# A change to a kernel

A Trainium2 kernel in Tile. Each change is traced through the code before it is run; then its result is given, and at the end why.

## The inputs

From the reference program:

~~~python
D_MODEL = 1024
BATCH = 1
SEQ = 512
DEPTH = 1
CHUNK = 64
S5_WIDTH = 512
S5_GROUP = 16
S5_GROUPS = S5_WIDTH // S5_GROUP
S5_STATE = 64
DT_MIN = 1e-3
DT_MAX = 1e-1
MLA_HEADS = 8
QK_NOPE = 64
QK_ROPE = 32
V_HEAD = 64
Q_LORA = 384
KV_LORA = 256
ROPE_THETA = 10000.0
Q_BLOCK = 128
SGU_WIDTH = 512
SGU_GROUPS = 4
SGU_CHUNK = 128
N_BRANCH = 3
BRANCH_WIDTH = 512
FF_HIDDEN = -(-8 * D_MODEL // (3 * 256)) * 256
DEEPNORM_ALPHA = (2 * DEPTH) ** 0.25
DEEPNORM_BETA = (8 * DEPTH) ** -0.25
LN_EPS = 1e-5
RMS_EPS = 1e-6
NEG_INF = -1e30
IN_WIDTHS = (S5_WIDTH, Q_LORA, KV_LORA, QK_ROPE, SGU_WIDTH, SGU_WIDTH, N_BRANCH * D_MODEL)
IN_OFFSETS = tuple(int(o) for o in np.cumsum(IN_WIDTHS)[:-1])
IN_WIDTH = sum(IN_WIDTHS)
_first_inputs = first_inputs
_narrow_inputs = first_inputs
DEPTH_2 = 2
N_MIXERS = 2
N_ATTN_LAYERS = (DEPTH_2 + 1) // 2
N_MLSTM_LAYERS = DEPTH_2 // 2
DIL_CONFIGS = ((128, 1), (512, 4), (2048, 16))
N_GROUPS = len(DIL_CONFIGS)
ATTN_HEADS = 8
def setup_inputs(seed=0):
    out = dict(first_inputs(seed))
    for name, value in second_inputs(seed + 1).items():
        if name != "x":
            out[name + "_2"] = value
    return out
def setup_inputs(seed=0):
    import zlib
    import numpy as np
    out = dict(_drawn_inputs(seed))
    spreads = {}
    factors = {'s5_b_glu': 8.0,
     'attn_norm_2': 8.0,
     'attn_w_in_2': 8.0,
     'attn_w_out_2': 8.0,
     'mlstm_norm_2': 64.0,
     'mlstm_w_in_2': 64.0,
     'mlstm_conv_w_2': 200.0,
     'mlstm_conv_b_2': 200.0,
     'mlstm_ig_bias_2': 200.0,
     'mlstm_fg_bias_2': 200.0,
     'mlstm_head_gain_2': 200.0,
     'mlstm_w_out_2': 64.0,
     'ffn_norm_2': 8.0,
     'ffn_w_in_2': 8.0,
     'ffn_w_out_2': 8.0}
    for name, (base, spread) in spreads.items():
        noise = np.random.default_rng([zlib.crc32(name.encode()), seed]).standard_normal(out[name].shape)
        drawn = base * np.exp(spread * noise) if base else spread * noise
        out[name] = jnp.asarray(drawn.astype(out[name].dtype))
    for name, factor in factors.items():
        out[name] = (out[name] * factor).astype(out[name].dtype)
    return out
~~~

## The kernel

This version passes the check below. Parts that the changes do not touch are left out, as marked.

~~~python
import math
import numpy as np
import concourse.bass as bass
import concourse.tile as tile
from concourse import mybir
from concourse.masks import make_identity
F32 = mybir.dt.float32
F32R = mybir.dt.float32r
I32 = mybir.dt.int32
AF = mybir.ActivationFunctionType
ALU = mybir.AluOpType
AX = mybir.AxisListType
P = 128
T = 512
NT = 4
D = 1024
KD = 8
FFH = 2816
NEG = -1e30
# ... lines 20 to 33 left out
class Bg:
    def __init__(self, gen, rate=1.0, delay=0.0):
        self.gen = gen
        self.delay = delay
        self.every = 1.0 / rate
        self.at = None
        self.done = False
    def one(self):
        if not self.done:
            try:
                return next(self.gen)
            except StopIteration:
                self.done = True
    def steps(self, now):
        if self.at is None:
            self.at = now + self.delay
        n = 0
        while not self.done and self.at <= now:
            n += 1
            self.at += self.every
        return n
    def hold(self, now, lag):
        if lag:
            self.at = max(self.at, now + lag)
    def finish(self):
        while not self.done:
            self.one()
# ... lines 61 to 98 left out
class Core:
# ... lines 100 to 110 left out
        self.pend = []
        self.bgs = []
# ... lines 113 to 118 left out
    def nm(self, s):
        self.n += 1
        return f"{s}_{self.n}"
    def page(self, shape=None, dt=F32, name="pg"):
        return self.pg.tile(list(shape or [P, 1024]), dt, tag="pg", name=self.nm(name))
    def split_page(self, name="hl", w=512):
        return self.page([P, 2, w], F32R, name)
    def xtile(self, name="xT"):
        return self.xp.tile([P, 4, 2, T], F32R, tag="xT", name=self.nm(name))
    def t2(self, w=512, dt=F32, name="t2"):
        return self.tp.tile([P, 520], dt, tag="t2", name=self.nm(name))[:, :w]
    def small(self, shape, dt=F32, name="s", tag=None, bufs=None):
        return self.sm.tile(list(shape), dt, tag=tag or name, name=self.nm(name), bufs=bufs)
    def ps(self, name="ps"):
        return self.pp.tile([P, 512], F32, tag="ps", name=self.nm(name), bufs=8)
    def split(self, hi, lo, src, hi_eng="act", lo_eng="dve", half=False, later=None):
        nc = self.nc
        if half:
            nc.scalar.activation(hi, src, AF.Copy, scale=0.5)
            nc.vector.scalar_tensor_tensor(lo, src, 0.5, hi.bitcast(F32), op0=ALU.mult, op1=ALU.subtract)
            return
        if hi_eng == "act":
            nc.scalar.copy(hi, src)
        elif hi_eng == "dve":
            nc.vector.tensor_copy(hi, src)
        else:
            nc.gpsimd.tensor_copy(hi, src)
        eng = nc.vector if lo_eng == "dve" else nc.gpsimd
        f = lambda: eng.tensor_tensor(lo, src, hi.bitcast(F32), op=ALU.subtract)
        if later is None:
            f()
        else:
            later.append(f)
# ... lines 152 to 160 left out
    def prefetch(self, n_raw, n_split):
        nc = self.nc
        n_raw, n_split = min(n_raw, len(self.specs)), min(n_split, len(self.specs))
        while self.i_split < n_split or self.i_raw < n_raw:
            if self.i_raw < n_raw and self.i_raw - self.i_split < self.RAW:
                srcs, kt, n, _ = self.specs[self.i_raw]
# ... lines 167 to 209 left out
        self.pend = list(evacs)
# ... lines 211 to 216 left out
        self.bgs = [b for b in self.bgs if not b.done]
    def flush(self):
        for f in self.pend:
            f()
        self.pend = []
    def linear_fm(self, lin, xT, evac):
# ... lines 223 to 240 left out
        if self.left:
# ... lines 242 to 244 left out
            for gi in range(first):
                ents = lin.groups[gi]
                ps = [self.ps("fm") for _ in ents]
                for ci, (k0, kk) in enumerate(ch):
                    hl = self.slab(lin, idx)
# ... lines 250 to 266 left out
        for gi in range(first, len(lin.groups)):
            ents = lin.groups[gi]
            ps = [self.ps("fm") for _ in ents]
            for ci, (k0, kk) in enumerate(ch):
                hl = self.slab(lin, idx)
# ... lines 272 to 281 left out
    def linear_tm(self, lin, xT, evac, tail=2, post=None):
        idx = 0
        for gi, ents in enumerate(lin.groups):
            n = sum(e[1] for e in ents)
            ps = [self.ps("tm") for _ in range(NT)]
# ... lines 287 to 334 left out
        self.bgs = [b for b in self.bgs if not b.done]
    def drain(self, *bgs):
# ... lines 337 to 339 left out
        self.bgs = [b for b in self.bgs if not b.done]
    def rsqrt(self, ms, shape, eng=None):
        eng = eng or self.nc.vector
        p, n = shape
        it = self.small([P, n], I32, "rq_i", tag=f"rq_i{n}", bufs=2)[:p]
        y = self.small([P, n], F32, "rq_y", tag=f"rq_y{n}", bufs=4)[:p]
        t = self.small([P, n], F32, "rq_t", tag=f"rq_t{n}", bufs=2)[:p]
        self.nc.vector.tensor_scalar(it, ms.bitcast(I32), 1, None, op0=ALU.logical_shift_right)
        self.nc.vector.tensor_scalar(it, it, -1, 0x5F3759DF, op0=ALU.mult, op1=ALU.add)
        cur = it.bitcast(F32)
        for _ in range(3):
            if n == 1 and eng is self.nc.vector:
                eng.scalar_tensor_tensor(t, cur, ms, cur, op0=ALU.mult, op1=ALU.mult)
            else:
                eng.tensor_tensor(t, cur, cur, op=ALU.mult)
                eng.tensor_tensor(t, t, ms, op=ALU.mult)
            eng.tensor_scalar(t, t, -0.5, 1.5, op0=ALU.mult, op1=ALU.add)
            eng.tensor_tensor(y, cur, t, op=ALU.mult)
            cur = y
        return y
    def rms_scale(self, src, width, junk):
        nc = self.nc
        ss = self.small([P, 1], F32, "ss", bufs=4)
        nc.scalar.activation(junk, src, AF.Square, accum_out=ss)
        ms = self.small([P, 1], F32, "ms", bufs=4)
        nc.vector.tensor_scalar(ms, ss, 1.0 / width, 1e-6, op0=ALU.mult, op1=ALU.add)
        return self.rsqrt(ms, (P, 1))
    def ln_stats(self, src, width):
        nc = self.nc
        nchunk = width // 512
        st = self.small([P, nchunk, 6], F32, "bst", tag=f"bst{nchunk}", bufs=4)
        for c in range(nchunk):
            nc.vector.bn_stats(st[:, c, :], src[:, c * 512 : (c + 1) * 512])
        mv = self.small([P, 2], F32, "bmv", bufs=4)
        nc.vector.bn_aggr(mv, st)
        ve = self.small([P, 1], F32, "bve", bufs=4)
        nc.vector.tensor_scalar(ve, mv[:, 1:2], 1e-5, None, op0=ALU.add)
        return mv[:, 0:1], self.rsqrt(ve, (P, 1))
    def reduce_angle(self, ang, p0, p1, n):
        nc = self.nc
        sl = slice(p0, p1)
# ... lines 381 to 383 left out
        nc.vector.tensor_scalar(k[sl, :n], k[sl, :n], MAGIC, None, op0=ALU.subtract)
# ... lines 385 to 392 left out
    def sincos(self, r, p0, p1, n, sin_out, cos_out):
        nc = self.nc
        sl = slice(p0, p1)
# ... lines 396 to 403 left out
    def bcast_row(self, row, width, name="bc", page=None):
        pg = page if page is not None else self.page(name=name)
# ... lines 406 to 410 left out
    def fm_pe(self, src, nk=KD):
# ... lines 412 to 418 left out
    def fm_split(self, pss, tiles, t, order="same", hi_eng="act"):
        for ps, x in zip(pss, tiles):
            src = ps.rearrange("p (k q) -> p k q", k=4)
            if order == "same":
                dst = [x[:, :, c, t * P : (t + 1) * P] for c in range(2)]
            elif order == "r2n":
                dst = [x[:, :, c, :].rearrange("p k (l r) -> p k l r", r=4)[:, :, :, t] for c in range(2)]
            else:
                src = ps.rearrange("p (k l r) -> p k l r", k=4, r=4)
                dst = [
                    x[:, :, c, :].rearrange("p k (r l) -> p k l r", r=4)[:, :, 32 * t : 32 * t + 32, :] for c in range(2)
                ]
            self.split(dst[0], dst[1], src, hi_eng=hi_eng)
# ... lines 432 to 443 left out
    def run(self):
# ... lines 445 to 451 left out
        ) as self.xp, tc.tile_pool(name="pg", bufs=self.NPG) as self.pg:
            with tc.manual_schedule():
                self.consts()
                self.plan_all()
                h, xT = self.block1()
                self.block2(h, xT)
    def plan_all(self):
        ins = self.ins
        L = {}
        def pair(c0, n):
            return [[(c0 + 256 * g, P), (c0 + 256 * g + P, P)] for g in range(n)]
        def fm(name, w, K, groups, kt=4, k0=0, rot=0):
            L[name] = self.plan(Lin(w, K, groups, "fm", kt, k0, rot))
        def tm(name, w, K, groups, kt=2, k0=0):
            L[name] = self.plan(Lin(w, K, groups, "tm", kt, k0))
        halves = [[(0, 512)], [(512, 512)]]
        nh = FFH // P // 2
        def ffn(name, w_in, w_out):
            for part in range(2):
                j0 = part * nh
                fm(f"{name}i{part}", w_in, D, [[((j0 + j) * P, P), (FFH + (j0 + j) * P, P)] for j in range(nh)])
                tm(f"{name}o{part}", w_out, nh * P, halves, 2, j0)
        w = ins["w_in"][0]
        tm("sgv", w, D, [[(1696, 512)]])
        fm("sgu", w, D, pair(1184, 2))
        fm("u5", w, D, pair(0, 2))
        tm("cq", w, D, [[(512, 384)]])
        tm("ckv", w, D, [[(896, 288)]])
        fm("gates", w, D, pair(2208, 12))
        fm("br2", ins["w_branch"][0, 2], 512, pair(0, 4))
        fm("glu", ins["s5_w_glu"][0], 512, pair(0, 2))
        fm("br0", ins["w_branch"][0, 0], 512, pair(0, 4))
        fm("br1", ins["w_branch"][0, 1], 512, pair(0, 4))
        tm("wo", ins["w_out"][0], D, halves)
        ffn("f1", ins["ffn_w_in"][0], ins["ffn_w_out"][0])
        w = ins["attn_w_in_2"][0]
        def head(hd):
            fm(f"qk{hd}", w, D, [[(g * 3072 + hd * P, P), (g * 3072 + 1024 + hd * P, P)] for g in range(3)], rot=32)
            tm(f"v{hd}", w, D, [[(g * 3072 + 2048 + hd * P, P) for g in range(3)]])
        self.attn_order = [0, 1, 2, 3, "a0:3", 4, 5, 6, 7, "a3:8"]
        for e in self.attn_order:
            if isinstance(e, int):
                head(e)
            else:
                h0, h1 = (int(x) for x in e[1:].split(":"))
# ... lines 497 to 504 stand in the diff
        self.L = L
    def resid(self, lin, xT, h, gain, first, post=None, stats=None, tail=2):
        nc = self.nc
        def ev(gi, t, ps):
            cs = slice(gi * 512, gi * 512 + 512)
            dst = h[t][:, cs]
            if gain is None:
                nc.vector.tensor_tensor(dst, ps, dst, op=ALU.add)
            else:
                s = self.t2(name="rs")
                nc.vector.tensor_tensor(s, ps, gain[:, cs], op=ALU.mult)
                if first:
                    nc.vector.scalar_tensor_tensor(dst, dst, f32(ALPHA), s, op0=ALU.mult, op1=ALU.add)
                else:
                    nc.vector.tensor_tensor(dst, dst, s, op=ALU.add)
            if stats:
                stats(t, gi)
        self.linear_tm(lin, xT, ev, tail, post)
    def swiglu(self, name, xT, h, gain, first, post=None, stats=None):
        nc = self.nc
        for part in range(2):
            hid = []
            def ev(gi, ps):
# ... lines 528 to 531 left out
                self.split(pg[:, 0, :], pg[:, 1, :], s)
                hid.append(pg)
            self.linear_fm(self.L[f"{name}i{part}"], xT, ev)
            self.flush()
            last = part == 1
            self.resid(
                self.L[f"{name}o{part}"], hid, h, gain, first and part == 0, post if last else None, stats if last else None
            )
            self.flush()
    def rms_post(self, h, gain_row, name, order="same", fp32_out=None):
        nc = self.nc
        g = self.bcast_row(gain_row, D, name + "g")
        ss = self.small([P, NT, 2], name="rss", bufs=2)
# ... lines 545 to 547 left out
        def stats(t, half):
            j = self.t2(name="junk")
            nc.scalar.activation(j, h[t][:, half * 512 : half * 512 + 512], AF.Square, accum_out=ss[:, t, half : half + 1])
        def el1(t):
            ms = self.small([P, 1], name="ms", bufs=4)
            nc.vector.tensor_tensor(ms, ss[:, t, 0:1], ss[:, t, 1:2], op=ALU.add)
            nc.vector.tensor_scalar(ms, ms, 1.0 / D, 1e-6, op0=ALU.mult, op1=ALU.add)
            r = self.rsqrt(ms, (P, 1))
            xn[t] = self.page(name="xn")
            for c in range(2):
                cs = slice(c * 512, c * 512 + 512)
                nc.vector.scalar_tensor_tensor(xn[t][:, cs], h[t][:, cs], r, g[:, cs], op0=ALU.mult, op1=ALU.mult)
        def pe(t):
            if not xts:
                xts.extend(self.xtile() for _ in range(2))
            pss[t] = self.fm_pe(xn[t])
        def el2(t):
            self.fm_split(pss.pop(t), xts, t, order)
        return stats, (el1, pe, el2), xts
class Block1(Core):
# ... lines 568 to 574 left out
        ps = self.ps("ct")
# ... lines 576 to 578 left out
    def first_input(self):
# ... lines 580 to 593 left out
        for k in range(KD):
# ... lines 595 to 603 left out
        xp = [self.page([P, 2, 512], name="xf") for _ in range(4)]
        xf = [xp[k // 2][:, k % 2, :] for k in range(KD)]
        for k in range(KD):
# ... lines 607 to 609 left out
            nc.scalar.copy(xf[k], ps)
        self.prefetch(self.RAW, 0)
        for k in range(KD):
# ... lines 613 to 619 left out
        ps = self.ps("adac")
        for j in range(2):
            for b in range(KD):
# ... lines 623 to 629 left out
        xts = [self.xtile("hT") for _ in range(2)]
        def scaled(k):
            if k < KD:
# ... lines 633 to 636 left out
        for k in range(KD):
            scaled(k + 1)
            self.split(xts[k // 4][:, k % 4, 0, :], xts[k // 4][:, k % 4, 1, :], xf[k])
        for _ in vec_cols:
            pass
        return xts
    def ada_gen(self, j, plus_one, dst, ahead=2, dma=None, eng=None):
# ... lines 644 to 651 left out
        def load(k):
            if k < KD:
# ... lines 654 to 731 left out
        for i, dst in enumerate((sc, sh)):
            nc.sync.dma_start(dst[0].rearrange("(b p) -> b p", p=P), z[:, i, :])
        yield
    def vec_cols(self):
        nc = self.nc
        rows = self.small([40, P], name="vrows", bufs=1)
# ... lines 738 to 744 left out
        ps = self.ps("vc")
# ... lines 746 to 835 left out
        ps = self.ps("s5t")
# ... lines 837 to 910 left out
    def s5_main(self, uf):
# ... lines 912 to 916 left out
        def rows(i):
# ... lines 918 to 1018 left out
        ps = self.ps("sgut")
# ... lines 1020 to 1025 left out
    def sgu_gen(self, sv, su):
        nc = self.nc
        gb = self.page(name="sgb")
# ... lines 1029 to 1034 left out
        mv = self.small([P, NT, 2], name="sgmv", bufs=1)
        yield
        for t in range(NT):
            st = self.small([P, 6], name="sgst", bufs=2)
# ... lines 1039 to 1042 left out
        rs = self.rsqrt(ve, (P, NT))
# ... lines 1044 to 1088 left out
    def rope_fm(self, dst, src, tab, p0, pool=True):
# ... lines 1090 to 1097 left out
        eng.tensor_tensor(dst, t[sl], sh[sl], op=ALU.add)
# ... lines 1099 to 1131 left out
        ps = self.ps("kpeT")
# ... lines 1133 to 1139 left out
    def mla_gen(self, prep, res):
# ... lines 1141 to 1181 left out
            ps = self.ps("mv")
# ... lines 1183 to 1195 left out
        qts, kf, ups, ss_, sm_, pr_, pt_, pts_, ops_ = {}, {}, {}, {}, {}, {}, {}, {}, {}
# ... lines 1197 to 1233 left out
        def s_el(i):
            h, t = divmod(i, 4)
            n = P * (t + 1)
            ss = ss_.pop(i)
# ... lines 1238 to 1245 left out
        def s_exp(i):
            h, t = divmod(i, 4)
            ss, mx = sm_[i]
            dn = sm_[i] = self.small([P, 1], name="mdn", bufs=4)
# ... lines 1250 to 1289 left out
        def o_el(h):
# ... lines 1291 to 1293 left out
            rs = slice(64 * (h % 2), 64 * (h % 2) + 64)
# ... lines 1295 to 1340 left out
        for i, pg in enumerate(res):
            self.dump(f"ymlah{i}", pg[:, 0, :].bitcast(F32))
            self.dump(f"ymlal{i}", pg[:, 1, :].bitcast(F32))
    def block1(self):
        nc = self.nc
        ins = self.ins
        L = self.L
# ... lines 1348 to 1429 left out
        def branch(b, y, first, last):
# ... lines 1431 to 1437 left out
            def ev(gi, ps):
                for mi in range(2):
# ... lines 1440 to 1446 left out
                    if last:
                        pg = self.split_page("mT")
                        d, s = "p (r l) -> p r l", "p (l r) -> p r l"
                        self.split(
# ... lines 1451 to 1455 left out
                load(2 * gi + 2)
                load(2 * gi + 3)
            self.linear_fm(L[f"br{b}"], y, ev)
            self.flush()
        self.grain = 2
        yt = self.xtile("yT")
        for q in range(4):
            self.split(yt[:, q, 0, :], yt[:, q, 1, :], su[q])
# ... lines 1464 to 1467 left out
        for q in range(4):
            nc.scalar.activation(uf[q], uf[q], AF.Gelu_apprx_tanh)
            self.split(zt[:, q, 0, :], zt[:, q, 1, :], uf[q])
        ys5 = []
        def ev_glu(gi, ps):
            for mi in range(2):
                m = 2 * gi + mi
                s = self.t2(name="glu")
                nc.scalar.activation(s, ps[mi], AF.Tanh, bias=self.vc[:, 36 + m : 37 + m], scale=0.5)
                nc.vector.scalar_tensor_tensor(s, s, 1.0, uf[m], op0=ALU.add, op1=ALU.mult)
                pg = self.split_page("ys5")
                self.split(pg[:, 0, :], pg[:, 1, :], s, half=True)
                self.dump(f"ys5{m}", s)
                ys5.append(pg)
        self.linear_fm(L["glu"], XT([zt]), ev_glu)
        self.flush()
# ... lines 1484 to 1496 left out
        st, post, xts = self.ln_post(xr, gg, bb)
# ... lines 1498 to 1502 left out
        self.resid(L["wo"], mT, xr, g1, True, post, st)
        del mT
        self.grain = 4
        self.bgs += [Bg(self.ln_rest(xr, lnr), 1.0, 5.0), Bg(self.ada_gen(5, True, g2), 0.3, 12.0)]
        self.bgs.append(Bg(self.attn_consts(), 0.2, 50.0))
        lg = self.bcast_row(ins["ln2_g"][0], D, "ln2g")
        lb = self.bcast_row(ins["ln2_b"][0], D, "ln2b")
        st, post, nxt = self.ln_rms_post(xr, lg, lb, ins["attn_norm_2"][0])
        self.swiglu("f1", XT(xts), xr, Late(g2), True, post, st)
# ... lines 1512 to 1514 left out
    def ln_stats_to_cols(self, bst, t):
        nc = self.nc
        mv = self.small([P, 2], name="bmv", bufs=4)
        nc.vector.bn_aggr(mv, bst[:, t])
        ve = self.small([P, 1], name="bve", bufs=4)
        nc.vector.tensor_scalar(ve, mv[:, 1:2], 1e-5, None, op0=ALU.add)
        rs = self.rsqrt(ve, (P, 1))
        nb = self.small([P, 1], name="bnb", bufs=4)
        nc.vector.scalar_tensor_tensor(nb, mv[:, 0:1], -1.0, rs, op0=ALU.mult, op1=ALU.mult)
        return rs, nb
    def ln_post(self, xr, gg, bb):
# ... lines 1526 to 1530 left out
        def el1(t):
            rs, nb = self.ln_stats_to_cols(bst, t)
            h2[t] = self.page(name="h2")
            for c in range(2):
                cs = slice(c * 512, c * 512 + 512)
                nc.scalar.activation(xr[t][:, cs], xr[t][:, cs], AF.Identity, bias=nb, scale=rs)
            for c in range(2):
                cs = slice(c * 512, c * 512 + 512)
                nc.vector.tensor_tensor(h2[t][:, cs], xr[t][:, cs], gg[:, cs], op=ALU.mult)
                (nc.gpsimd, nc.vector)[c].tensor_tensor(h2[t][:, cs], h2[t][:, cs], bb[:, cs], op=ALU.add)
        def pe(t):
            if not xts:
                xts.extend(self.xtile() for _ in range(2))
            pss[t] = self.fm_pe(h2[t])
        def el2(t):
            self.fm_split(pss.pop(t), xts, t)
# ... lines 1547 to 1555 left out
    def ln_rms_post(self, xr, lg, lb, gain_row):
# ... lines 1557 to 1562 left out
        def el1(t):
            rs, nb = self.ln_stats_to_cols(bst, t)
            xn[t] = self.page(name="xn")
            ss = self.small([P, 2], name="lrss", bufs=4)
            for c in range(2):
                cs = slice(c * 512, c * 512 + 512)
                nc.scalar.activation(xr[t][:, cs], xr[t][:, cs], AF.Identity, bias=nb, scale=rs)
            for c in range(2):
                cs = slice(c * 512, c * 512 + 512)
                nc.vector.tensor_tensor(xr[t][:, cs], xr[t][:, cs], lg[:, cs], op=ALU.mult)
                (nc.gpsimd, nc.vector)[c].tensor_tensor(xr[t][:, cs], xr[t][:, cs], lb[:, cs], op=ALU.add)
            for c in (1, 0):
                cs = slice(c * 512, c * 512 + 512)
                nc.scalar.activation(xn[t][:, cs], xr[t][:, cs], AF.Square, accum_out=ss[:, c : c + 1])
            ms = self.small([P, 1], name="ms", bufs=4)
            nc.vector.tensor_tensor(ms, ss[:, 0:1], ss[:, 1:2], op=ALU.add)
            nc.vector.tensor_scalar(ms, ms, 1.0 / D, 1e-6, op0=ALU.mult, op1=ALU.add)
            r = self.rsqrt(ms, (P, 1))
            for c in range(2):
                cs = slice(c * 512, c * 512 + 512)
                nc.vector.scalar_tensor_tensor(xn[t][:, cs], xr[t][:, cs], r, g[:, cs], op0=ALU.mult, op1=ALU.mult)
        def pe(t):
            if not xts:
                xts.extend(self.xtile() for _ in range(2))
            pss[t] = self.fm_pe(xn[t])
        def el2(t):
            self.fm_split(pss.pop(t), xts, t)
        return stats, (el1, pe, el2), xts
class Block2(Block1):
    S5_RATE = 0.85
    ADA_AT = 4.0
    ADA_AT2 = 4.5
# ... lines 1595 to 1601 stand in the diff
        nc = self.nc
        mk = [self.page([P, 2, 512], name="amask") for _ in range(2)]
        self.am0 = []
        for r in range(4):
            m = mk[r // 2][:, r % 2, :]
            mv = m.rearrange("p (a b) -> p a b", a=4)
            nc.gpsimd.memset(m, 0.0)
            nc.gpsimd.affine_select(
                mv, mv, pattern=[[-1, 4], [-4, P]], compare_op=ALU.is_ge, fill=NEG, base=r, channel_multiplier=4
            )
            nc.gpsimd.affine_select(
                mv, mv, pattern=[[1, 4], [4, P]], compare_op=ALU.is_ge, fill=NEG, base=128 - r, channel_multiplier=-4
            )
# ... lines 1615 to 1631 left out
        ps = self.ps("oh")
# ... lines 1633 to 1644 left out
    def dil_attn(self, h, xT):
        nc = self.nc
        ins = self.ins
        L = self.L
        scale = f32(P ** -0.5)
        oT = {}
        def qk_gen(hd, g, ps, S):
            yield
            fs = [self.t2(name="qkf") for _ in range(2)]
            J = self.t2(name="qkj")
            sh = self.t2(name="qks")
            for i in range(2):
                nc.scalar.copy(J[64 + 32 * i : 96 + 32 * i], ps[i][96:128])
            jr = slice(64, 128)
            nc.vector.stream_shuffle(sh[jr], J[jr], self.ROT)
            for i in range(2):
                nc.scalar.copy(fs[i][0:96], ps[i][0:96])
# ... lines 1662 to 1666 left out
            hl = []
            for i, f in enumerate(fs):
                nc.scalar.copy(f[96:128], J[64 + 32 * i : 96 + 32 * i])
                pg = self.split_page("qk")
                self.split(pg[:, 0, :], pg[:, 1, :], f)
                hl.append(pg)
            q, k = hl
            yield 2
            for half in range(2 if g == 0 else 1):
                pss = []
                for r in range(NT):
                    rs = slice(r * P, r * P + P)
                    if g == 0:
                        if r // 2 == half:
                            ss = self.ps("as")
                            pss.append(ss)
                            self.mm3(ss, (q[:, 0, rs], q[:, 1, rs]), (k[:, 0, :], k[:, 1, :]), True, True)
                    else:
                        if r == 0:
                            ss = self.ps("as")
                            pss.append(ss)
                        self.mm3(ss[:, rs], (q[:, 0, rs], q[:, 1, rs]), (k[:, 0, rs], k[:, 1, rs]), True, True)
# ... lines 1689 to 1699 left out
                if g == 2:
                    self.bgs.append(Bg(soft_gen(hd, S), 1.0))
                yield
        def soft_gen(hd, S):
            dn = {}
            for k in range(NT + 1):
                yield
                if k < NT:
# ... lines 1708 to 1711 left out
                    dn[k] = self.small([P, 1], name="adn", bufs=4)
                    nc.scalar.activation(s, s, AF.Exp, bias=mx, scale=scale, accum_out=dn[k])
                if k >= 1:
                    rd = self.small([P, 1], name="ard", bufs=4)
                    nc.vector.reciprocal(rd, dn[k - 1])
# ... lines 1717 to 1719 left out
            for b in range(6):
# ... lines 1721 to 1725 left out
                self.split(pg[:, 0, :], pg[:, 1, :], pt)
                pts.append(pg)
                yield 2 if b == 5 else 1
            vs = vals.pop(hd)
# ... lines 1730 to 1735 left out
            for b in (4, 5):
                gs = slice((b - 3) * P, (b - 2) * P)
                for r in range(NT):
                    rs = slice(r * P, r * P + P)
                    v = vs[r]
                    self.mm3(ops[:, rs], (v[:, 0, gs], v[:, 1, gs]), (pts[b][:, 0, rs], pts[b][:, 1, rs]), False, b == 5 and r == NT - 1)
                yield
                if b == 5:
                    o = self.split_page("oT")
                    self.split(o[:, 0, :], o[:, 1, :], ops)
# ... lines 1746 to 1749 left out
        class Outs:
            def __init__(self, h0):
                self.h0 = h0
            def __getitem__(self, k):
                while self.h0 + k not in oT:
                    core.idle()
                return oT[self.h0 + k]
        for e in self.attn_order:
            if isinstance(e, int):
                hd = e
                S = [None] * NT
                def ev_qk(g, ps, hd=hd, S=S):
                    self.bgs.append(Bg(qk_gen(hd, g, ps, S), 1.0))
                self.linear_fm(L[f"qk{hd}"], xT, ev_qk)
                vs = vals[hd] = []
                def ev_v(gi, t, ps, vs=vs, hd=hd):
                    pg = self.page([P, 2, 384], F32R, "av")
                    self.split(pg[:, 0, :], pg[:, 1, :], ps[:, :384])
                    vs.append(pg)
                self.linear_tm(L[f"v{hd}"], xT, ev_v)
                self.flush()
            else:
                h0, h1 = (int(x) for x in e[1:].split(":"))
                st = post = None
                if h1 == 8:
                    st, post, nxt = self.rms_post(h, ins["ffn_norm_2"][0], "fn")
                self.resid(L[e], Outs(h0), h, None, False, post, st, tail=1)
                self.flush()
                for hd in range(h0, h1):
                    oT.pop(hd)
        return XT(nxt)
    def mlstm_prep(self, out):
# ... lines 1782 to 1784 left out
        rows = self.t2(name="vrows")
        nc.gpsimd.dma_start(rows[0:32, :P], ins["mlstm_conv_w_2"][0].rearrange("j (m p) -> (j m) p", p=P))
        nc.gpsimd.dma_start(rows[32:40, :P], ins["mlstm_conv_b_2"][0].rearrange("(m p) -> m p", p=P))
        nc.gpsimd.dma_start(rows[40:48, :P], ins["mlstm_head_gain_2"][0].rearrange("(m p) -> m p", p=P))
# ... lines 1789 to 1792 left out
        gb = self.small([40, 1], name="gbias", bufs=1)
        nc.gpsimd.dma_start(gb[0:8, :], ins["mlstm_ig_bias_2"][0].unsqueeze(1))
        nc.gpsimd.dma_start(gb[32:40, :], ins["mlstm_fg_bias_2"][0].unsqueeze(1))
# ... lines 1796 to 1798 left out
        nc.tensor.transpose(pc[:, :48], rows[:48, :P], self.ident[:48, :48])
# ... lines 1800 to 1802 left out
        wgh = self.t2(320, F32R, "wgh").rearrange("p (k n) -> p k n", k=8)
        wgl = self.t2(320, F32R, "wgl").rearrange("p (k n) -> p k n", k=8)
        self.split(wgh, wgl, wg)
        out.extend([cw, gb, wgh, wgl])
        yield
    def mlstm_rows(self, xT, gb, wgh, wgl, R):
        nc = self.nc
        gps = self.ps("gps")
        for k in range(KD):
            self.mm3(
                gps[:40, :], (wgh[:, k, :], wgl[:, k, :]), (xT[k][:, 0, :], xT[k][:, 1, :]), k == 0, k == KD - 1
            )
        yield
        rp = [self.page([8, 2, 512], name="mrow") for _ in range(5)]
        ig, lf, b, A, M, wi, wsr, em, d0, tm = (rp[i // 2][:, i % 2, :] for i in range(10))
# ... lines 1818 to 1820 left out
        nc.vector.tensor_scalar(ig, gps[0:8], gb[0:8, :], None, op0=ALU.add)
        nc.vector.tensor_scalar(lf, gps[32:40], gb[32:40, :], None, op0=ALU.add)
        nc.vector.tensor_scalar(tm, lf, -1.0, None, op0=ALU.mult)
        nc.vector.tensor_tensor(tm, tm, lf, op=ALU.max)
        nc.scalar.activation(tm, tm, AF.Exp, scale=-1.0)
        yield
        yield
        nc.vector.tensor_scalar(tm, tm, 1.0, None, op0=ALU.add)
        nc.scalar.activation(tm, tm, AF.Ln)
        yield
        yield
        nc.vector.scalar_tensor_tensor(lf, lf, 0.0, tm, op0=ALU.min, op1=ALU.subtract)
        nc.vector.tensor_tensor_scan(b, d0, lf, 0.0, op0=ALU.mult, op1=ALU.add)
        nc.vector.tensor_tensor(A, ig, b, op=ALU.subtract)
        nc.vector.memset(tm, 0.0)
        nc.vector.tensor_copy(c3(tm)[:, 1:8, 0:1], c3(b)[:, 0:7, 63:64])
        nc.vector.tensor_tensor_scan(M, tm, A, 0.0, op0=ALU.add, op1=ALU.max)
# ... lines 1838 to 1842 left out
        nc.vector.tensor_tensor(cs, mp, ml, op=ALU.subtract)
# ... lines 1844 to 1846 left out
        nc.vector.tensor_tensor(c3(wi), mp.unsqueeze(2).to_broadcast([8, 8, 64]), c3(M), op=ALU.subtract)
        nc.scalar.activation(wi, wi, AF.Exp)
        nc.vector.tensor_tensor(c3(wsr), c3(A), ml.unsqueeze(2).to_broadcast([8, 8, 64]), op=ALU.subtract)
# ... lines 1850 to 1854 left out
        self.split(Ms[:8, 0, :], Ms[:8, 1, :], M)
# ... lines 1856 to 1872 left out
        tps = self.ps("mtc")
        for t in range(NT):
            for i, src in enumerate((A, wi, wsr, em)):
                nc.tensor.transpose(
                    tps[:, (t * 4 + i) * 8 : (t * 4 + i) * 8 + 8], src[:, t * P : t * P + P], self.ident[:8, :8]
                )
        csp = self.ps("mcs")
        for p in range(4):
            nc.tensor.matmul(csp[:, p * 8 : p * 8 + 8], sel[:, 2 * p : 2 * p + 2, :].rearrange("r h x -> r (h x)"), cs, start=True, stop=True)
        yield
        mc = self.small([P, NT, 4, 8], name="mcols", bufs=1)
        nc.vector.tensor_copy(mc.rearrange("p a b c -> p (a b c)"), tps[:, :128])
        csc = self.small([P, 32], name="mcsc", bufs=1)
# ... lines 1886 to 1896 stand in the diff
            g, i = divmod(j, 4)
            ts_ = slice(i * P, i * P + P)
            pg = self.page([P, 2, 4, P], F32R, "mqks")
            for b in range(2):
                for e in range(2):
                    self.split(pg[:, 0, 2 * b + e, :], pg[:, 1, 2 * b + e, :], qkf[4 * b + 2 * g + e][:, ts_])
            qk[j] = pg
            md = self.t2(1024 // 2, F32R, "mdia"), self.t2(512, F32R, "mdib")
            for a in range(2):
                nc.gpsimd.tensor_tensor(
                    md[a][:8].rearrange("h (e t) -> h e t", e=4),
                    Ms[:8, a, ts_].bitcast(F32).unsqueeze(1).to_broadcast([8, 4, P]),
                    sel[:, 4 * g : 4 * g + 4, 0:1].to_broadcast([8, 4, P]),
# ... lines 1910 to 1912 left out
        def a_pe(j):
            g, i = divmod(j, 4)
            ts_ = slice(i * P, i * P + P)
            kp, ep = self.ps("mkt"), self.ps("mE")
            for e in range(2):
                nc.tensor.transpose(kp[:, e * P : e * P + P], qkf[4 + 2 * g + e][:, ts_], self.ident)
            e3 = ep.rearrange("p (e t) -> p e t", e=4)
            nc.tensor.matmul(e3, self.idr, mk.unsqueeze(1).to_broadcast([P, 4, P]), start=True, stop=False)
            md = wt.pop(j)
# ... lines 1922 to 1924 left out
        def a_el(j):
            g, i = divmod(j, 4)
            kp, ep = pe.pop("a")
# ... lines 1928 to 1941 left out
            hl = self.t2(512, F32R, "mkws").rearrange("p (a b) -> p a b", a=2)
            self.split(hl[:, 0, :], hl[:, 1, :], k)
            kw[j] = hl
        def b_pe(j):
            s = qk[j]
            pss = [self.ps("mS") for _ in range(2)]
            for e in range(2):
                for a, b, st, sp in ((0, 0, True, False), (0, 1, False, False), (1, 0, False, True)):
                    for par in range(2):
                        rs = slice(64 * par, 64 * par + 64)
                        nc.tensor.matmul(
                            pss[par][:, e * P : e * P + P], s[rs, a, 2 + e, :], s[rs, b, e, :], start=st, stop=sp
                        )
            pe["b"] = pss
        def b_el(j):
            pss = pe.pop("b")
            w = wt.pop(j)
# ... lines 1959 to 1964 left out
            self.split(pg[:, 0, :], pg[:, 1, :], w)
            sm[j] = pg
        def u_pe(u):
            j, e = divmod(u, 2)
            g, i = divmod(j, 4)
            vv = vx[i][g]
            ups = [self.ps("mU") if 2 * i + c < 7 else None for c in range(2)]
            for a, b, st, sp in ((0, 0, True, False), (0, 1, False, False), (1, 0, False, True)):
                for c in range(2):
                    if ups[c] is not None:
                        ss = slice(64 * c, 64 * c + 64)
                        nc.tensor.matmul(
                            ups[c][:, :260],
                            kw[j][ss, a, e * P : e * P + P],
                            vv[ss, b, 2 * e : 2 * e + 2, :].rearrange("p h d -> p (h d)"),
                            start=st, stop=sp,
                        )
            pe["u"] = ups
        def u_el(u):
            j, e = divmod(u, 2)
# ... lines 1985 to 2006 stand in the diff
            g, i = divmod(j, 4)
            vv = vx[i][g]
            bk = [self.ps("mo") for _ in range(2)]
            for h in range(2):
                es = slice((2 * e + h) * P, (2 * e + h) * P + P)
                self.mm3(
                    bk[h][:, 260:390],
                    (sm[j][:, 0, es], sm[j][:, 1, es]),
                    (vv[:, 0, 2 * e + h, :], vv[:, 1, 2 * e + h, :]),
                    True,
                    True,
                )
            chl = inter.pop(u)
            for c in range(2):
                if chl[c] is not None:
                    self.mm3(
                        bk[c][:, :260],
                        (qk[j][:, 0, e, :], qk[j][:, 1, e, :]),
                        (chl[c][:, 0, :], chl[c][:, 1, :]),
                        True,
                        True,
                    )
            pe["o"] = bk
        def o_el(u):
            j, e = divmod(u, 2)
            g, i = divmod(j, 4)
            bk = pe.pop("o")
            if j % 2 == 0 and e == 0:
                num[j] = self.page([P, 2, 4, 130], name="num")
                num[j + 1] = num[j][:, 1]
                num[j] = num[j][:, 0]
            it = self.t2(260, name="mint")
# ... lines 2039 to 2051 stand in the diff
            g, i = divmod(j, 4)
# ... lines 2053 to 2061 stand in the diff
            ss = self.small([P, 4], name="mss", bufs=2)
            jk = self.t2(name="junk")
            for e in range(4):
# ... lines 2065 to 2073 stand in the diff
            g, e = divmod(k, 4)
            for i in range(NT):
                nc.tensor.transpose(ps[:, i * P : i * P + P], num[4 * g + i][:, e, 0:128], self.ident)
            pe["f"] = ps
        def fin_el(k):
            pg = self.split_page("mh")
            d, s = "p (r l) -> p r l", "p (l r) -> p r l"
            f = self.t2(name="mf")
            nc.vector.tensor_tensor(f, pe.pop("f"), og[k], op=ALU.mult)
# ... lines 2083 to 2129 stand in the diff
        L = self.L
        cw, gb, wgh, wgl = prep
        hsp = self.dr.tile([NT, P, D], F32, name="hspill")
        for t in range(NT):
# ... lines 2134 to 2147 stand in the diff
                a = self.t2(name="ca")
                nc.vector.tensor_scalar(a, ps[mi], cw[:, 24 + m : 25 + m], None, op0=ALU.mult)
                for j in (2, 1, 0):
                    nc.vector.scalar_tensor_tensor(
                        a, x[:, j : j + T], cw[:, j * 8 + m : j * 8 + m + 1], a, op0=ALU.mult, op1=ALU.add
                    )
                nc.scalar.activation(qkf[m], a, AF.Silu, bias=cw[:, 32 + m : 33 + m])
# ... lines 2155 to 2181 stand in the diff
        h = []
        for t in range(NT):
            pg = self.page(name="h")
            nc.gpsimd.dma_start(pg[:, :D], hsp[t])
            h.append(pg)
        core = self
        class Late:
            def __getitem__(s, k):
                while k not in mh:
                    core.idle()
                return mh[k]
        st, post, nx = self.rms_post(h, ins["ffn_norm_2"][1], "gn")
        self.resid(L["mwo"], Late(), h, None, False, post, st)
        return h, XT(nx)
    def final(self, h):
        nc = self.nc
        g = self.bcast_row(self.ins["final_norm_2"], D, "fing")
        ss = self.small([P, NT, 2], name="rss", bufs=2)
        ov = self.out[0].rearrange("(l r) d -> r l d", r=4)
        def stats(t, half):
            j = self.t2(name="junk")
            nc.scalar.activation(j, h[t][:, half * 512 : half * 512 + 512], AF.Square, accum_out=ss[:, t, half : half + 1])
        def el1(t):
            ms = self.small([P, 1], name="ms", bufs=4)
            nc.vector.tensor_tensor(ms, ss[:, t, 0:1], ss[:, t, 1:2], op=ALU.add)
            nc.vector.tensor_scalar(ms, ms, 1.0 / D, 1e-6, op0=ALU.mult, op1=ALU.add)
            r = self.rsqrt(ms, (P, 1))
            xn = self.page(name="xn")
            for c in range(2):
                cs = slice(c * 512, c * 512 + 512)
# ... lines 2212 to 2214 left out
    def block2(self, h, xT):
        ins = self.ins
        def dump(n, h):
            for t in range(NT):
                self.dump(f"{n}_{t}", h[t][:, :D])
        xT = self.dil_attn(h, xT)
        dump("h_a", h)
        st, post, nx = self.rms_post(h, ins["mlstm_norm_2"][0], "mn", "r2n")
        prep = []
        self.bgs.append(Bg(self.mlstm_prep(prep), 1.0))
        self.swiglu("f2", xT, h, None, False, post, st)
        dump("h_f", h)
        h, xT = self.mlstm(h, XT(nx, True), prep)
        dump("h_m", h)
        st, post, _ = self.final(h)
        self.swiglu("f3", xT, h, None, False, post, st)
# ... lines 2231 to 2271 left out
~~~

## The check

Each version is built for the chip and then run in the instruction-level simulator with its race detector on. The run must end, and the outputs must be finite and agree with the reference within bounds. A version can fail by a data race, a semaphore race, a deadlock, NaN or inf, wrong values, a read of memory that it has not written, or a refusal by the build. The simulator fills memory that was never written with NaN and refuses most reads of bytes that still belong to an earlier tile. Tile gives a tile its slot at its first write; tiles of one tag take their slots in the order in which the code first writes them, while other ready work may be reordered; a deadlock over slots is found when the kernel is built.

## Change 1, to the kernel above

~~~diff
--- before.py
+++ after.py
@@ -497,8 +497,9 @@
                 tm(e, ins["attn_w_out_2"][0], (h1 - h0) * P, halves, 2, h0)
         ffn("f2", ins["ffn_w_in_2"][0], ins["ffn_w_out_2"][0])
         w = ins["mlstm_w_in_2"][0]
-        fm("mqk", w, D, pair(0, 4))
-        tm("mv", w, D, [[(1024, 512)], [(1536, 512)]])
+        for g in range(2):
+            fm(f"mqk{g}", w, D, [[((4 * b + 2 * g + e) * P, P) for e in range(2)] for b in range(2)])
+            tm(f"mv{g}", w, D, [[(1024 + 512 * g, 512)]])
         fm("mo", w, D, [[(2048 + k * P, P)] for k in range(KD)], kt=8)
         tm("mwo", ins["mlstm_w_out_2"][0], D, halves)
         ffn("f3", ins["ffn_w_in_2"][1], ins["ffn_w_out_2"][1])
@@ -1595,7 +1596,7 @@
     SGU_RATE = 0.5
     Y_AT = 2
     ADA_RATE = 1.0
-    MLSTM_RATE = 1.0
+    MLSTM_RATE = 2.2
     MLA_RATE = 1.0
     grain = 4
     def attn_consts(self):
@@ -1886,11 +1887,12 @@
         nc.vector.tensor_copy(csc, csp[:, :32])
         R.update(mc=mc, csc=csc, Ms=Ms, sel=sel, neg=neg, mk=mk)
         yield
-    def mlstm_core(self, qkf, vx, og, R, mh):
+    def mlstm_core(self, qkf, vx, og, R, mh, ready):
         nc = self.nc
         mc, csc, Ms, sel, neg, mk = (R[k] for k in ("mc", "csc", "Ms", "sel", "neg", "mk"))
-        Cst = self.page([P, 4, 260], name="Cst")
-        nc.gpsimd.memset(Cst, 0.0)
+        Cst = [self.page([P, 4, 260], name="Cst") for _ in range(2)]
+        nc.gpsimd.memset(Cst[0], 0.0)
+        nc.gpsimd.memset(Cst[1], 0.0)
         qk, kw, wt, sm, num, inter = {}, {}, {}, {}, {}, {}
         pe = {}
         def split_qk(j):
@@ -1985,22 +1987,25 @@
             g, i = divmod(j, 4)
             p = 2 * g + e
             ups = pe.pop("u")
-            C = Cst[:, p, :]
-            chl = []
+            C = [Cst[i % 2][:, p, :], None, Cst[(i + 1) % 2][:, p, :]]
+            C[1] = self.t2(260, name="Cmid")
+            if i < 2:
+                nc.gpsimd.memset(C[1], 0.0)
+            chl = [None, None]
             for c in range(2):
                 if 2 * i + c > 0:
-                    hl = self.t2(520, F32R, name="chl").rearrange("p (a b) -> p a b", a=2)
-                    self.split(hl[:, 0, :], hl[:, 1, :], C)
-                    chl.append(hl)
-                else:
-                    chl.append(None)
+                    chl[c] = self.t2(520, F32R, name="chl").rearrange("p (a b) -> p a b", a=2)
+                    nc.scalar.copy(chl[c][:, 0, :], C[c])
                 if ups[c] is not None:
                     for h in range(2):
                         es, cs_ = slice(64 * h, 64 * h + 64), slice(130 * h, 130 * h + 130)
                         k = p * 8 + 2 * i + c
                         nc.vector.scalar_tensor_tensor(
-                            C[es, cs_], C[es, cs_], csc[es, k : k + 1], ups[c][es, cs_], op0=ALU.mult, op1=ALU.add
+                            C[c + 1][es, cs_], C[c][es, cs_], csc[es, k : k + 1], ups[c][es, cs_], op0=ALU.mult, op1=ALU.add
                         )
+            for c in range(2):
+                if chl[c] is not None:
+                    nc.vector.tensor_tensor(chl[c][:, 1, :], C[c], chl[c][:, 0, :].bitcast(F32), op=ALU.subtract)
             inter[u] = chl
         def o_pe(u):
             j, e = divmod(u, 2)
@@ -2039,13 +2044,15 @@
             for h in range(2):
                 cs_ = slice(130 * h, 130 * h + 130)
                 hd = 4 * g + 2 * e + h
-                dst = num[j][:, 2 * e + h, :]
                 for c in range(2):
                     rows = slice(64 * c, 64 * c + 64)
                     if 2 * i + c > 0:
                         nc.scalar.activation(it[rows, cs_], bk[c][rows, cs_], AF.Copy, scale=mc[rows, i, 1, hd : hd + 1])
-                    else:
-                        nc.vector.tensor_copy(dst[rows], bk[h][rows, 260:390])
+            for h in range(2):
+                cs_ = slice(130 * h, 130 * h + 130)
+                dst = num[j][:, 2 * e + h, :]
+                if i == 0:
+                    nc.vector.tensor_copy(dst[0:64], bk[h][0:64, 260:390])
                 rows = slice(64, 128) if i == 0 else slice(0, 128)
                 nc.vector.tensor_tensor(dst[rows], bk[h][rows, 260:390], it[rows, cs_], op=ALU.add)
         def norm(j):
@@ -2053,9 +2060,11 @@
             nm = num[j]
             dn = self.small([P, 2, 4], name="mdn2", bufs=2)
             dv = nm[:, :, 128:129].rearrange("p h o -> p (h o)")
-            nc.vector.tensor_scalar(dn[:, 0, :], dv, -1.0, None, op0=ALU.mult)
-            nc.vector.tensor_tensor(dn[:, 0, :], dn[:, 0, :], dv, op=ALU.max)
+            nc.vector.scalar_tensor_tensor(dn[:, 0, :], dv, -1.0, dv, op0=ALU.mult, op1=ALU.max)
             nc.vector.tensor_tensor(dn[:, 0, :], dn[:, 0, :], mc[:, i, 3, 4 * g : 4 * g + 4], op=ALU.max)
+            return dn
+        def norm1(j, dn):
+            nm = num[j]
             nc.vector.reciprocal(dn[:, 1, :], dn[:, 0, :])
             hv = nm[:, :, 0:128]
             nc.vector.tensor_tensor(hv, hv, dn[:, 1, :].unsqueeze(2).to_broadcast([P, 4, P]), op=ALU.mult)
@@ -2065,9 +2074,10 @@
                 nc.scalar.activation(jk[:, :P], nm[:, e, 0:128], AF.Square, accum_out=ss[:, e : e + 1])
             return ss
         def norm2(j, ss):
+            nc.gpsimd.tensor_scalar(ss, ss, 1.0 / P, 1e-6, op0=ALU.mult, op1=ALU.add)
+            return self.rsqrt(ss, (P, 4), nc.gpsimd)
+        def norm3(j, rs):
             hv = num[j][:, :, 0:128]
-            nc.vector.tensor_scalar(ss, ss, 1.0 / P, 1e-6, op0=ALU.mult, op1=ALU.add)
-            rs = self.rsqrt(ss, (P, 4))
             nc.vector.tensor_tensor(hv, hv, rs.unsqueeze(2).to_broadcast([P, 4, P]), op=ALU.mult)
         def fin_pe(k):
             ps = self.ps("tr")
@@ -2083,47 +2093,56 @@
             self.split(pg[:, 0, :].rearrange(d, r=4), pg[:, 1, :].rearrange(d, r=4), f.rearrange(s, r=4), half=True)
             mh[k] = pg
         split_qk(0)
-        pend = None
-        fins = []
-        for s in range(-2, 22):
+        stages = [norm, norm1, norm2, norm3]
+        pend = []
+        fins = list(range(KD))
+        s = -2
+        while s < 21 or fins:
             a = s // 2 + 1 if s % 2 == 0 and s < 14 else None
             b = (s + 1) // 2 if s % 2 and s < 14 else None
             u = s if 0 <= s < 16 else None
             o = s - 1 if 1 <= s < 17 else None
-            if s == 14:
-                fins += [0, 1, 2, 3]
-            if s == 18:
-                fins += [4, 5, 6, 7]
-            f = fins.pop(0) if fins else None
+            if (a == 4 or b == 3) and "qk" not in ready or u == 8 and vx[NT - 1][1] is None:
+                yield
+                yield
+                continue
+            if u is not None:
+                u_pe(u)
+                yield
+                u_el(u)
+                yield
+            f = None
             if a is not None:
                 a_pe(a)
             if b is not None:
                 b_pe(b)
-            if u is not None:
-                u_pe(u)
-            if o is not None:
-                o_pe(o)
-            if f is not None:
+            elif fins and s >= 13 + 4 * (fins[0] // 4) and fins[0] in og:
+                f = fins.pop(0)
                 fin_pe(f)
             yield
-            if u is not None:
-                u_el(u)
             if a is not None:
                 a_el(a)
             if b is not None:
                 b_el(b)
                 if b + 1 < 8:
                     split_qk(b + 1)
-            if pend:
-                norm2(*pend)
-                pend = None
+            if f is not None:
+                fin_el(f)
+            yield
+            if o is not None:
+                o_pe(o)
+            yield
             if o is not None:
                 o_el(o)
                 if o % 2 == 1:
-                    pend = (o // 2, norm(o // 2))
-            if f is not None:
-                fin_el(f)
-            yield
+                    pend.append((o // 2, None, 0))
+            todo, pend = pend, []
+            for j, v, st in todo:
+                v = stages[st](j) if st == 0 else stages[st](j, v)
+                if st < 3:
+                    pend.append((j, v, st + 1))
+            yield
+            s += 1
     def mlstm(self, h, xT, prep):
         nc = self.nc
         ins = self.ins
@@ -2134,14 +2153,15 @@
             nc.gpsimd.dma_start(hsp[t], h[t][:, :D])
         del h
         R = {}
-        rg = Bg(self.mlstm_rows(xT, gb, wgh, wgl, R), 0.5, 5.0)
+        rg = Bg(self.mlstm_rows(xT, gb, wgh, wgl, R), 1.0, 5.0)
         self.bgs.append(rg)
         qkp = [self.page([P, 2, 512], name="mqk") for _ in range(4)]
         qkf = [qkp[m // 2][:, m % 2, :] for m in range(8)]
-        def conv_gen(gi, ps):
+        ready = set()
+        def conv_gen(g, b, ps):
             for mi in range(2):
                 yield
-                m = 2 * gi + mi
+                m = 4 * b + 2 * g + mi
                 x = self.t2(520, name="cx")
                 nc.gpsimd.memset(x[:, 0:3], 0.0)
                 nc.scalar.copy(x[:, 3:515], ps[mi])
@@ -2155,27 +2175,34 @@
                 if m >= 4:
                     nc.gpsimd.tensor_scalar(qkf[m], qkf[m], 0.125, None, op0=ALU.mult)
                 yield
-        def ev_qk(gi, ps):
-            self.bgs.append(Bg(conv_gen(gi, ps), 1.0))
-        self.linear_fm(L["mqk"], xT, ev_qk)
+            if g == 1 and b == 1:
+                ready.add("qk")
+        def ev_qk(g):
+            return lambda b, ps: self.bgs.append(Bg(conv_gen(g, b, ps), 1.0))
+        self.linear_fm(L["mqk0"], xT, ev_qk(0))
         vx = [[None] * 2 for _ in range(NT)]
-        def ev_v(gi, t, ps):
+        def ev_v(g, t, ps):
             pg = self.page([P, 2, 4, 130], F32R, "vx")
             nc.gpsimd.memset(pg[:, 0, :, 128:129].bitcast(F32), 1.0)
             nc.gpsimd.memset(pg[:, 0, :, 129:130].bitcast(F32), 0.0)
             nc.gpsimd.memset(pg[:, 1, :, 128:130].bitcast(F32), 0.0)
             self.split(pg[:, 0, :, 0:128], pg[:, 1, :, 0:128], ps.rearrange("p (h d) -> p h d", h=4))
-            vx[t][gi] = pg
-        self.linear_tm(L["mv"], xT, ev_v)
+            vx[t][g] = pg
+        self.linear_tm(L["mv0"], xT, lambda gi, t, ps: ev_v(0, t, ps))
         self.flush()
         self.drain(*self.bgs)
-        ogp = [self.page([P, 2, 512], name="og") for _ in range(4)]
-        og = [ogp[k // 2][:, k % 2, :] for k in range(KD)]
+        ogp = []
+        og = {}
         def ev_o(k, ps):
+            og[k] = ogp[k // 2][:, k % 2, :]
             nc.scalar.activation(og[k], ps[0], AF.Tanh, scale=0.5)
             nc.vector.tensor_scalar(og[k], og[k], 1.0, cw[:, 40 + k : 41 + k], op0=ALU.add, op1=ALU.mult)
         mh = {}
-        self.bgs.append(Bg(self.mlstm_core(qkf, vx, og, R, mh), self.MLSTM_RATE))
+        self.bgs.append(Bg(self.mlstm_core(qkf, vx, og, R, mh, ready), self.MLSTM_RATE))
+        self.linear_fm(L["mqk1"], xT, ev_qk(1))
+        self.linear_tm(L["mv1"], xT, lambda gi, t, ps: ev_v(1, t, ps))
+        self.flush()
+        ogp.extend(self.page([P, 2, 512], name="og") for _ in range(4))
         self.linear_fm(L["mo"], xT, ev_o)
         self.flush()
         del xT, og, ogp, qkf, qkp
~~~

### Trace

1. The diff, hunk by hunk.
 - Plan: `mqk` becomes `mqk0`, `mqk1` (two groups each, index b), `mv` becomes `mv0`, `mv1`.
 - `MLSTM_RATE` goes from 1.0 to 2.2.
 - `mlstm_core` gains `ready`; `Cst` goes from one `pg` page to two, both memset.
 - `u_el`: state runs `C[0]` (Cst[i % 2]) to `C[1]` (a t2 tile, `Cmid`) to `C[2]` (the other Cst). Hi copies move to the scalar engine, lo subtracts come last.
 - `o_el`: copies and adds are regrouped.
 - `norm` is split into four stages, with `norm2` on GpSimd.
 - Loop: `while` with gates on `ready`, `vx` and `og`.
 - `mlstm`: `conv_gen(g, b)`, `ev_v(g, ...)`, late `og` pages, core started before `mqk1`.

2. Plan columns. Old `pair(0, 4)` gave columns m·128 with m = 2·gi + mi. New columns are (4b + 2g + e)·128, and `conv_gen` uses `m = 4 * b + 2 * g + mi`. For g=0: m = 0,1 then 4,5; for g=1: m = 2,3 then 6,7. `split_qk` reads `qkf[4 * b + 2 * g + e]`, the same numbering. `mv{g}` starts at 1024 + 512g, as before. Plan order (mqk0, mv0, mqk1, mv1, mo) equals the call order. These names agree.

3. Are group 1 data present when read? `split_qk(4)` is called after `b_el(3)`, and the gate stops `b == 3` (s=5) until `"qk"` is in `ready`. That is added at the end of `conv_gen(1, 1)`, after its two mi trips. Does g=1, b=0 finish earlier? Both generators run at rate 1.0 and b=0 is queued first. Tile orders recorded reads after earlier recorded writes, and the b=0 generator starts a group ahead with the same number of yields. `vx[i][1]` is first used at u=8, gated on `vx[NT - 1][1]`, whose evacuation is the last in t. Closed by that gate, as far as the printed lines go.

4. `u_el`, first trip. u=0: j=0, g=0, i=0, e=0, p=0. `C = [Cst[0][:, 0, :], None, Cst[1][:, 0, :]]`. `C[1] = self.t2(260, name="Cmid")` is then memset because i<2. For c=0 there is no chl. The updates write `C[1][0:64, 0:130]` and `C[1][64:128, 130:260]`, two diagonal blocks. For c=1, `nc.scalar.copy(chl[1][:, 0, :], C[1])` reads all 128 partitions and 260 columns. The off-diagonal blocks (rows 0:64 columns 130:260, rows 64:128 columns 0:130) come from the memset. Then `C[2]` gets its diagonals, and its off-diagonals are zero from `memset(Cst[1], 0.0)`. This trip is sound.

5. `u_el`, middle trip. u=2, 3 give j=1, i=1: memset again. u=4 gives j=2, i=2: `C[0] = Cst[0]`, holding the state after four chunks, so that ping-pong is right. `C[1]` is again a new tile. Is it perhaps the same memory as an earlier Cmid, whose zeros would remain? `t2` returns `self.tp.tile([P, 520], dt, tag="t2", ...)[:, :w]`: each call is a new tile in a ring shared by chl, mdia, mdib, mkws, mint, junk and others. Nothing binds the i=2 tile to an i=0 tile's slot, and even in that slot the bytes would belong to an older tile. With `if i < 2` false there is no memset.

6. Which bytes of that i=2 Cmid are written before its read? For c=0, 2i+c = 4, `ups[0]` exists since 4 < 7, so the two h writes cover the diagonal blocks only. No other line writes this tile. Then c=1: `nc.scalar.copy(chl[1][:, 0, :], C[1])` reads [128, 260] in full, including 64 × 130 fp32 in each of two off-diagonal blocks. Those bytes hold an earlier t2 tile's data, or were never written. The later `tensor_tensor(chl[1][:, 1, :], C[1], ...)` reads them too. The read is unconditional at u=4 on every schedule, since 2i+c = 5 > 0. It recurs for u = 5, 6, 7 and 12 to 15. Had it run, `o_pe` contracts over all 128 partitions, so another head's rows would enter the sum. The finding stands.

7. `o_el`. For i=0, `it` is written only on rows 64:128 (c=1); the copy covers `dst[0:64]`, the add rows 64:128. For i>0, both c write `it`, rows 0:128. No unwritten `it` bytes are read.

8. Norm stages. Is `norm2` legal on GpSimd? `ss` and the rsqrt tiles are SBUF, and the Trainium skill's GPSIMD page bars PSUM access, so there is no conflict on that count. The one-instruction `dn` reads SBUF dv twice at the same start. Closed.

9. Timing of `fin_pe` against `norm3`. o=15 falls at s=16, so j=7 passes norm at 16, norm1 at 17, norm2 at 18, norm3 at 19, each at the end of the trip. At s=13, b=7 takes the branch, so fins 0 to 3 go at the earliest at s=14, 15, 16, 17. Fin 4 can go at s=18, its transpose of `num[7]` ahead of norm2 and norm3, and fin 5 at s=19 ahead of norm3. That would leave heads 4 and 5 without their RMS scale on the last 128 rows. `fins[0] in og` may delay it; how fast `og` fills depends on left-out lines of `linear_fm`. A possible wrong value, later than step 6.

10. Slots. The second Cst page adds one `pg` slot while og pages come later, and t2 gains one Cmid per u. NPG and the t2 `bufs` are left out, so no total can be formed. PSUM: u's two banks are allocated and consumed before a and b start, so peak use within a trip does not grow on the printed lines.

11. Weighing. Step 6 is certain whatever the schedule: the i=2 Cmid is read in full with half its columns per partition unwritten. Step 9 depends on pacing and comes later. A build deadlock over slots cannot be shown from the printed lines. The forecast is a refused read of stale or unwritten SBUF bytes at u=4.

Verdict before the run: it reads memory that it has not written, or goes out of bounds (chance of passing: 4 in 100).

### Result

The version read memory that it had not written, or went out of bounds.

~~~text
RuntimeError: Attempt to read data for sbuf tensor Cmid_2795_16543 (id: 2169) accessed memory that's potentially conflicting with
  - chl_2753_16341 (line 129, 
~~~

## Trying a fix

Step 6 found it: `Cmid_2795_16543` is a `Cmid` tile without its memset, read in full by the hi copy or lo subtract. `chl_2753_16341` is the earlier t2 tile owning those off-diagonal bytes; `line 129` belongs to `chl`, and the message is cut there.

~~~diff
--- before.py
+++ after.py
@@ -1990,6 +1990,5 @@
             C = [Cst[i % 2][:, p, :], None, Cst[(i + 1) % 2][:, p, :]]
             C[1] = self.t2(260, name="Cmid")
-            if i < 2:
-                nc.gpsimd.memset(C[1], 0.0)
+            nc.gpsimd.memset(C[1], 0.0)
             chl = [None, None]
             for c in range(2):
~~~

Every `Cmid` now gets zeros in all 260 columns before the two diagonal updates, so both full-width reads at u = 4 to 7 and 12 to 15 find written bytes. The patch adds eight GpSimd memsets and no tile; for i at least 2, `Cmid` takes its slot before `chl`, as at i = 1. The remaining risk is step 9: `fin_pe(4)` may precede `norm3(7)` unless `og` comes late. Chance of passing: 77 in 100.

The patched version gave wrong values.

~~~text
output 0 (1, 512, 1024): relative error 6.397e-01 (under 2e-2 is asked for); farthest at (0, 447, 351): -3.438518524169922 for 2.827517509460449
~~~

### A second try, on top of the first

The refused `Cmid` read is gone, so the first cause held; a wrong value shows that it hid. The message puts the worst element at row 447, inside the last 128 rows, 384 to 511, as step 9 suspected. `o_el(15)` falls in s = 16, so `norm`, `norm1`, `norm2` and `norm3` of j = 7 close trips 16 to 19. The new test `s >= 13 + 4 * (fins[0] // 4)` admits head 4 from s = 17; with heads 0 to 3 taken at 14 to 17, heads 4 and 5 are transposed at 18 and 19, ahead of `norm3`, likely with `og` filled by then. Group 1 must wait until s = 20. For group 0, `norm3(3)` closes s = 11, so 13 is late enough. A factor of 7 gives 13 and 20.

~~~diff
--- before.py
+++ after.py
@@ -2116,5 +2116,5 @@
             if b is not None:
                 b_pe(b)
-            elif fins and s >= 13 + 4 * (fins[0] // 4) and fins[0] in og:
+            elif fins and s >= 13 + 7 * (fins[0] // 4) and fins[0] in og:
                 f = fins.pop(0)
                 fin_pe(f)
~~~

Heads 4 to 7 now start at s = 20 at the earliest, after all four stages of j = 7 are traced, so each transpose reads scaled rows. The loop still ends, because it runs on while `fins` is not empty. The four last `mh` pages move by two trips at most, and the `num` pages live that much longer; a shortage of `pg` slots is the new risk. That `og` was filled early enough is inferred. Chance of passing: 80 in 100.

The patched version passed the check.

The runs differ only by the factor 7, so they bear out the ordering fault; the memset ran alone first and ended the refusal. Both patches cure; not run on a chip. Group 1 starts later: heads 4 to 7 can each wait two trips, since one head is taken per trip. The loop ends because `s` rises until the test admits the last head, once `og` is filled; `or fins` in its condition only keeps it running until then. A test that `norm3` of j = 4g + 3 has run would also do. "owning those off-diagonal bytes" is inferred: the message says only "potentially conflicting". That `og` was filled rested on left-out lines.

## Why change 1 failed

Two rules decide. Most reads of bytes that still belong to an earlier tile are refused, as the stated check says, so a tile taken anew from a shared tag must be written wherever such a read covers it. Before the change, one fully cleared `Cst` page, updated in place on its diagonal blocks, kept the zeros.

The second fault is one of program order: Tile makes a read wait for writes traced before it, so a transpose traced ahead of an in-place scaling takes the unscaled values. Before the change, the last `norm2` ran at s = 17 and `fins += [4, 5, 6, 7]` came at s = 18. The pipeline grew by two stages, and the test that replaced that line did not allow for them.

By the code a chip would be harmed (not run): `o_pe` multiplies the whole of `chl` by all 128 rows of `qk`, so stale values enter the output.

The trace in hindsight. Step 6 decided the first result. Its list of affected trips recounts correctly: j = 2, 3, 6, 7 give u = 4 to 7 and 12 to 15. Of its alternatives, stale or never written, the message points to stale.

Step 9 decided the second. Its count holds, and the wrong values, gone once group 1 waits for s = 20 in the patched version, show that pacing did not hide the fault.

One sentence of step 1 is false: the hi copies do not move to the scalar engine, since the old `self.split(hl[:, 0, :], hl[:, 1, :], C)` used the default `hi_eng="act"`, which already issued `nc.scalar.copy`. Only the lo subtracts moved, behind the state updates, and the verdict did not rest on it.

Steps 3 and 10 rested on left-out lines, for the generators' pacing and the pool sizes; the passing run met no slot deadlock.

To carry over. When state that relied on zeros from one full memset moves to a tile taken anew on each trip of a shared tag, check on every trip that the bytes read are all written in that trip's tile before the read, since a memset on early trips says nothing about later tiles. When a pipeline gains stages, recount the trip at which its last stage ends against every test that starts a reader.
